# A change to a kernel

A Trainium2 kernel in raw Bass. Each change is traced through the code before it is run; then its result is given, and at the end why.

## The inputs

From the reference program:

~~~python
D_MODEL = 1024
BATCH = 1
SEQ = 1024
DEPTH = 1
DEC_BATCH = 8
DEC_SEQ = 1
PAST_LEN = 8192
PAGE_SIZE = 128
MIX_WIDTH = D_MODEL
A_WIDTH = 3 * MIX_WIDTH // 8
A_HEADS = 4
A_HEAD_DIM = A_WIDTH // A_HEADS
CHUNK = 128
B_WIDTH = 3 * MIX_WIDTH // 8
B_BLOCKS = 8
B_BLOCK_DIM = B_WIDTH // B_BLOCKS
CONV_WIDTH = 4
LRU_C = 8.0
C_WIDTH = MIX_WIDTH - A_WIDTH - B_WIDTH
C_HEADS = 4
C_HEAD_DIM = C_WIDTH // C_HEADS
N_MEM = 256
IN_WIDTH = 3 * A_WIDTH + 2 * B_WIDTH + 2 * C_WIDTH
EPS = 1e-6
kernel_name = "hymba_gmlp_rglru_memxattn_step"
_drawn_inputs = setup_inputs
def setup_inputs(seed: int = 0) -> dict:
    key = jax.random.key(seed)
    ks = jax.random.split(key, 32)
    f32 = jnp.float32
    nrm = lambda k, s, sc: jax.random.normal(k, s, f32) * sc
    a_init = jax.random.uniform(ks[20], (DEPTH, B_WIDTH), f32, 0.9, 0.999)
    return {
        "x_prompt": nrm(ks[0], (BATCH, SEQ, D_MODEL), 1.0),
        "x_sample": nrm(ks[1], (DEC_BATCH, DEC_SEQ, D_MODEL), 1.0),
        "mem_prompt": nrm(ks[2], (BATCH, N_MEM, D_MODEL), 1.0),
        "cache_mem_k": nrm(ks[3], (DEPTH, DEC_BATCH, N_MEM, C_HEADS, C_HEAD_DIM), 1.0),
        "cache_mem_v": nrm(ks[4], (DEPTH, DEC_BATCH, N_MEM, C_HEADS, C_HEAD_DIM), 1.0),
        "state_conv": nrm(ks[5], (DEPTH, DEC_BATCH, CONV_WIDTH - 1, B_WIDTH), 1.0),
        "state_h": nrm(ks[6], (DEPTH, DEC_BATCH, B_WIDTH), 0.5),
        "g_pre": 1.0 + nrm(ks[7], (DEPTH, D_MODEL), 0.02),
        "g_post": 1.0 + nrm(ks[8], (DEPTH, D_MODEL), 0.02),
        "w_in": nrm(ks[9], (DEPTH, D_MODEL, IN_WIDTH), D_MODEL ** -0.5),
        "w_out": nrm(ks[10], (DEPTH, MIX_WIDTH, D_MODEL), MIX_WIDTH ** -0.5),
        "g_v": 1.0 + nrm(ks[11], (DEPTH, A_WIDTH), 0.02),
        "w_s": nrm(ks[12], (DEPTH, A_HEADS, CHUNK, CHUNK), CHUNK ** -0.5),
        "b_s": 1.0 + nrm(ks[13], (DEPTH, A_HEADS, CHUNK), 0.02),
        "w_conv": nrm(ks[14], (DEPTH, CONV_WIDTH, B_WIDTH), CONV_WIDTH ** -0.5),
        "b_conv": nrm(ks[15], (DEPTH, B_WIDTH), 0.01),
        "w_a": nrm(ks[16], (DEPTH, B_BLOCKS, B_BLOCK_DIM, B_BLOCK_DIM), B_BLOCK_DIM ** -0.5),
        "b_a": nrm(ks[17], (DEPTH, B_WIDTH), 0.01),
        "w_x": nrm(ks[18], (DEPTH, B_BLOCKS, B_BLOCK_DIM, B_BLOCK_DIM), B_BLOCK_DIM ** -0.5),
        "b_x": nrm(ks[19], (DEPTH, B_WIDTH), 0.01),
        "lru_lambda": jnp.log(a_init) - jnp.log1p(-a_init),
        "g_mem": 1.0 + nrm(ks[21], (DEPTH, D_MODEL), 0.02),
        "w_mk": nrm(ks[22], (DEPTH, D_MODEL, C_WIDTH), D_MODEL ** -0.5),
        "w_mv": nrm(ks[23], (DEPTH, D_MODEL, C_WIDTH), D_MODEL ** -0.5),
    }
def setup_inputs(seed=0):
    import zlib
    import numpy as np
    out = dict(_drawn_inputs(seed))
    spreads = {}
    factors = {'g_post': 38.735,
     'g_v': 25.641,
     'b_s': 45.084,
     'b_a': 22.797,
     'b_x': 8.0,
     'g_mem': 20.508,
     'cache_mem_k': 3.904,
     'cache_mem_v': 3.118}
    for name, (base, spread) in spreads.items():
        noise = np.random.default_rng([zlib.crc32(name.encode()), seed]).standard_normal(out[name].shape)
        drawn = base * np.exp(spread * noise) if base else spread * noise
        out[name] = __import__('jax').numpy.asarray(drawn.astype(out[name].dtype))
    for name, factor in factors.items():
        out[name] = (out[name] * factor).astype(out[name].dtype)
    return out
~~~

## The kernel

This version passes the check below. Parts that the changes do not touch are left out, as marked.

~~~python
from contextlib import ExitStack
import numpy as np
import concourse.bass as bass
from concourse import mybir
F = mybir.dt.float32
R = mybir.dt.float32r
ALU = mybir.AluOpType
ACT = mybir.ActivationFunctionType
AX = mybir.AxisListType
P = 128
DM = 1024
NT, NS = 1024, 8
TT = NT + NS
KT = DM // P
NG = 3
GN = TT // NG
NCH = NT // P
LASTC = TT - P
EPS = 1e-6
NM, MT = 256, 2
NH, HD = 4, 64
AH, AD = 4, 96
AW = AH * AD
LRU_C = 8.0
T_Q, T_GC, T_XB, T_V, T_GA, T_GB, T_U, N_TILES = 0, 2, 4, 7, 10, 13, 16, 19
ATT0 = 4
PAR = {}
_at = 0
for _name, _n in (("g_pre", 8), ("g_mem", 8), ("w_conv", 12), ("b_conv", 3), ("b_a", 3), ("b_x", 3),
                  ("lam", 3), ("st_conv", 72), ("st_h", 24), ("b_s", 4)):
    PAR[_name] = _at
# ... lines 32 to 37 stand in the diff
        self.eng, self.sem, self.base, self.k = eng, sem, 0, 0
    def mark(self, ins):
        ins.then_inc(self.sem, 1)
        self.k += 1
    def wait(self):
        self.eng.wait_ge(self.sem, self.base + self.k)
    def link(self, ins):
        self.mark(ins)
        self.wait()
def build(nc, d):
    with ExitStack() as ctx:
        def sb(name, shape, dt=F):
            return ctx.enter_context(nc.sbuf_tensor(name, shape, dt))
        def sem(name):
            return ctx.enter_context(nc.semaphore(name))
# ... lines 53 to 70 stand in the diff
        ssv, rstdv = sb("ssv", [P, 36]), sb("rstdv", [P, 36])
        mx, negm = sb("mx", [P, 4]), sb("negm", [P, 4])
        sums, rsum = sb("sums", [P, 4]), sb("rsum", [P, 4])
        nba, nsp, lt = sb("nba", [P, 3]), sb("nsp", [P, 3]), sb("lt", [P, 6, 3])
        qb = sb("qb", [P, 2, NS, NH])
        sy, ry = sb("sy", [P, 4]), sb("ry", [P, 2])
# ... lines 77 to 97 stand in the diff
            if n in (0, 1, 7):
                return w_stage[:, n % 7, :], 16
            return (wo_early[:, n - 2, :] if n < 6 else zT[:, 0, 0:DM]), 16
        def pc(name, i=0, n=1):
            return par[:, PAR[name] + i:PAR[name] + i + n]
        par_in, rows_in, gatew_in, wsT_in, memn_in = map(sem, (
            "par_in", "rows_in", "gatew_in", "wsT_in", "memn_in"))
        memT_in = [sem(f"memT_in{i}") for i in range(4)]
        wm_in = [sem(f"wm_in{i}") for i in range(4)]
        xT_in = [sem(f"xT_in{k}") for k in range(KT)]
        w_in = [sem(f"w_in{i}") for i in range(2)]
        x_in = [sem(f"x_in{i}") for i in range(2)]
        c_in = [sem(f"cache_in{i}") for i in range(6)]
        wo_in = [sem(f"wo_in{i}") for i in range(KT)]
        gpost_in = sem("gpost_in")
        y_stored = [sem(f"y_stored{i}") for i in range(2)]
        kv_stored, conv_stored, h_stored, vs_stored = map(sem, (
            "kv_stored", "conv_stored", "h_stored", "vs_stored"))
        const_set, w_masked, wlo_done, qc_done, xsq_done, whi_done, xhi_done = map(sem, (
# ... lines 117 to 127 stand in the diff
        ixc_done, gbm_done = sem("ixc_done"), sem("gbm_done")
        q_done = sem("q_done")
        y_half, ysq_half, y_last = map(sem, ("y_half", "ysq_half", "y_last"))
        vsq_done, vsum_done, vroot_done, vms_done, vr_done, vn_done = map(sem, (
            "vsq_done", "vsum_done", "vroot_done", "vms_done", "vr_done", "vn_done"))
        gasig_done, ga_done, gar_done = map(sem, ("gasig_done", "ga_done", "gar_done"))
        sp_done, mix_done, mT_done, a_done = map(sem, ("sp_done", "mix_done", "mT_done", "a_done"))
        decay_done, rest_done, root_b_done, scan_done, placed = map(sem, (
            "decay_done", "rest_done", "root_b_done", "scan_done", "placed"))
        gbsig_done, b_done = map(sem, ("gbsig_done", "b_done"))
        qb_done, s1c_done, s2_done, snegm_done, sp_exp, sp_norm, s3_done, s3c_done, cs_done = map(sem, (
# ... lines 139 to 147 left out
        def _(sp):
            def load_w(m, slot):
                sp.dma_start(w_stage[:, slot, :], d["w_tiles"][m]).then_inc(w_in[slot], 16)
            def load_cache(n):
                if n >= 6:
                    sp.wait_ge(cache_read, n - 5)
                src = d["kcT"][n] if n < NS else d["vc"][n - NS]
# ... lines 155 to 161 left out
            for i in range(4):
                kk = slice(2 * i, 2 * i + 2)
# ... lines 164 to 244 left out
            for n in range(2):
                half = slice(n * 512, (n + 1) * 512)
# ... lines 247 to 255 left out
        def _(pe):
# ... lines 257 to 262 left out
            def gemm(m, g, slot):
                if g == 0:
                    pe.wait_ge(wlo_done, m + 1)
                pe.wait_ge(z_used, m * 3 + (g - 2))
                for k in range(KT):
                    last = parts(g, slot, k, slice(g * GN, (g + 1) * GN))
                last.then_inc(z_done, 1)
            pe.wait_ge(wlo_done, 1)
            for k in range(KT):
                pe.wait_ge(xlo_done, k + 1)
                for g in range(NG):
                    last = parts(g, 0, k, slice(g * GN, (g + 1) * GN))
                    if k == KT - 1:
                        last.then_inc(z_done, 1)
# ... lines 277 to 290 stand in the diff
                src = probs[:, c * P:(c + 1) * P] if c < NCH else probsT[:, 0:P]
# ... lines 292 to 298 stand in the diff
                for mt in range(MT):
# ... lines 300 to 317 stand in the diff
                    for b in range(2):
                        pe.wait_ge(p_done, s * 4 + (2 + 2 * b))
                        for n in range(4):
                            last = pe.transpose(ps[:, 5 + b, n * P:(n + 1) * P],
# ... lines 322 to 340 stand in the diff
                for gate in range(2):
                    n = (j * 3 + g) * 2 + gate
                    if n >= 3:
                        pe.wait_ge(gate_used, n - 2)
# ... lines 345 to 347 left out
                    cols, bank = slice(g * GN, (g + 1) * GN), 3 + n % 3
# ... lines 349 to 351 left out
                    for x, kin in pairs:
                        if kin != j:
                            r, c = (slice(96, 128), slice(0, 32)) if kin < j else (slice(0, 32), slice(96, 128))
                            last = pe.matmul(ps[c, bank, 0:GN], gate_w[r, gate, x, c], mixT[r, 3 + kin, cols],
                                             start=False, stop=True, skip_group_check=True)
                    last.then_inc(gate_done, 1)
            def col0(c):
                return min(c * P, LASTC)
# ... lines 360 to 378 stand in the diff
                    for t in range(2):
                        last = pe.matmul(ps[:, 5, mt * 32 + n * NH:mt * 32 + (n + 1) * NH],
                                         cache_ring[:, n % 6, t * NM + mt * P:t * NM + (mt + 1) * P],
                                         qb[:, t, n, :], start=(t == 0), stop=(t == 1))
                last.then_inc(cache_read, 1)
            def sample_values(n):
                part = NS + n
                pe.wait_ge(c_in[part % 6], 16 * (part // 6 + 1))
                for t in range(2):
                    at = (t * NS + n) * NH
# ... lines 389 to 393 left out
            pe.wait_ge(qb_done, 4)
            for g in range(NG):
                gemm(13, g, 1)
# ... lines 397 to 402 stand in the diff
                if g == 0:
                    pe.wait_ge(s1c_done, 1)
                    for mt in range(MT):
# ... lines 406 to 420 stand in the diff
                    pe.wait_ge(sp_norm, 1)
                    pe.wait_ge(gate_used, 12)
                    for mt in range(MT):
                        last = pe.matmul(ps[:, 5, mt * 32:(mt + 1) * 32], p_s[:, mt * P:(mt + 1) * P],
                                         ident[0:32, 0:32], start=True, stop=True)
# ... lines 426 to 435 stand in the diff
            for g in range(NG):
                gemm(16, g, 0)
                gates(2, g)
            pe.wait_ge(a_done, 9)
# ... lines 440 to 449 left out
                        last = product(u, k, n, x)
                last.then_inc(y_done, 1)
# ... lines 452 to 463 stand in the diff
                    pe.wait_ge(y_used, i * 2 + (v + 1))
                    project(i * 2 + (v + 2), 1 - v)
# ... lines 466 to 472 left out
        def _(act):
            own = Tally(act, act_own)
            def split_w(m, slot, arrived):
                act.wait_ge(w_in[slot], arrived)
                if not isinstance(m, int) or m >= 2:
                    act.wait_ge(z_done, m * 3 + (-3))
                act.activation(w_hi[:, slot, :], w_stage[:, slot, :], ACT.Copy).then_inc(whi_done, 1)
            def split_tile(m):
                split_w(m, m % 2, 16 * (m // 2 + 1))
            act.wait_ge(lam_done, 1)
            act.activation(lt[:, 1, :], lt[:, 0, :], ACT.Exp, scale=-1.0).then_inc(elam_done, 1)
            split_tile(0)
            act.wait_ge(par_in, 16)
            for k in range(KT):
                if k == 6:
# ... lines 488 to 493 stand in the diff
            for c in range(9):
                act.wait_ge(x_in[c % 2], 16 * (c // 2 + 1))
                if c:
                    act.wait_ge(xsq_done, c)
                act.activation(probsT[:, 0:DM], x_ring[:, c % 2, 0:DM], ACT.Square,
                               accum_out=ssq[:, c:c + 1]).then_inc(xsq_done, 1)
# ... lines 500 to 504 left out
            act.wait_ge(kvp_done, 1)
            act.wait_ge(rep_done, 1)
            for mt in range(MT):
                act.activation(kv[:, mt, :], ps[:, 3 + mt, :], ACT.Copy, scale=rstd[:, 9 + mt:10 + mt]).then_inc(kv_done, 1)
# ... lines 509 to 535 stand in the diff
                    act.wait_ge(gate_done, n + 1)
                    act.activation(dst[:, g * GN:(g + 1) * GN], ps[:, 3 + n % 3, 0:GN], ACT.Sigmoid,
                                   bias=pc(bias, j)).then_inc(gate_used, 1)
            def decay(j):
                act.wait_ge(gate_used, 6 * (j + 1))
                act.wait_ge(placed, 2 * j)
                act.activation(s_th, s_r, ACT.Tanh, scale=nsp[:, j:j + 1]).then_inc(decay_done, 1)
                act.activation(s_a2, s_r, ACT.Exp, scale=lt[:, 5, j:j + 1]).then_inc(decay_done, 1)
                act.wait_ge(decay_done, 3 * j + 2)
                act.activation(s_r, s_r, ACT.Exp, scale=nsp[:, j:j + 1]).then_inc(decay_done, 1)
            def place(j):
# ... lines 547 to 549 left out
                act.activation(mixT[:, 3 + j, :], s_th, ACT.Copy).then_inc(placed, 1)
                act.activation(h_last[:, j, :], s_th[:, NT - 1:TT], ACT.Copy).then_inc(placed, 1)
            def root_b(j):
# ... lines 553 to 559 stand in the diff
            act.wait_ge(pTp_done, 16)
            act.wait_ge(qb_done, 4)
            act.wait_ge(conv_done, 3)
            act.wait_ge(conv_stored, 48)
            for g in range(NG):
                gate_sigmoids(0, g)
                for c in range(3 * g, 3 * g + 3):
                    act.wait_ge(vt_done, c + 1)
# ... lines 568 to 589 left out
            act.activation(p_s, ps[0:32, 5, 0:NM], ACT.Exp, bias=sst[:, 1:2], scale=HD ** -0.5,
                           accum_out=sst[:, 2:3]).then_inc(sp_exp, 1)
            gate_sigmoids(1, 1)
            gate_sigmoids(1, 2)
            place(0)
            split_tile(16)
# ... lines 596 to 602 stand in the diff
                act.wait_ge(gbm_done, g)
                act.activation(s_sig, zT[:, 8 + g, :], ACT.Sigmoid).then_inc(gbsig_done, 1)
# ... lines 605 to 611 left out
            def split_o(c0, slot):
                act.activation(o_hi[:, slot, :].rearrange("p (k n) -> p k n", k=KT),
                               mixT[:, :, bass.ds(c0, P)], ACT.Copy).then_inc(ohi_done, 1)
            def y_stats(c, u):
# ... lines 616 to 622 stand in the diff
            act.wait_ge(z_done, 3 * (N_TILES - 1))
            act.wait_ge(c_done, NCH)
            act.wait_ge(b_done, 3)
            act.wait_ge(z_used, 3 * (N_TILES - 1) + 1)
            split_o(0, 1)
            act.wait_ge(z_done, 3 * N_TILES)
            for n, k in enumerate(K_ORDER):
                act.wait_ge(wo_in[n], 16)
                act.activation(wo_hi[:, k, 0:DM], wo_source(n)[0], ACT.Copy).then_inc(wohi_done, 1)
# ... lines 632 to 641 left out
            act.wait_ge(y_done, 7)
            split_o(LASTC, 1)
# ... lines 644 to 650 stand in the diff
        @block.gpsimd
        def _(pool):
            own = Tally(pool, pool_own)
            def low_w(m, slot):
                pool.wait_ge(whi_done, m + 1)
                pool.tensor_tensor(w_lo[:, slot, :], w_stage[:, slot, :], w_hi[:, slot, :].bitcast(F),
                                   ALU.subtract).then_inc(wlo_done, 1)
            own.link(pool.memset(ident[:, :], 0.0))
            pool.affine_select(out=ident[:, :], in_=ident[:, :], compare_op=ALU.not_equal, fill=1.0, base=0,
                               pattern=[[-1, P]], channel_multiplier=1).then_inc(const_set, 1)
# ... lines 661 to 666 stand in the diff
            pool.affine_select(out=wsT[:, :, :], in_=wsT[:, :, :], compare_op=ALU.is_ge, fill=0.0, base=0,
                               pattern=[[0, AH], [1, P]], channel_multiplier=-1).then_inc(w_masked, 1)
            low_w(4, 0)
            pool.wait_ge(q_done, 3)
# ... lines 671 to 677 stand in the diff
                pool.tensor_tensor(s_i, s_i, mixT[:, 3 + j, :], ALU.mult).then_inc(ixc_done, 1)
            low_w(13, 1)
# ... lines 680 to 682 left out
            for q, (c0, n) in enumerate(((0, 4), (4, 4), (8, 1))):
                pool.wait_ge(vr_done, q + 1)
                pool.tensor_tensor(v_tok[:, c0:c0 + n, :], v_tok[:, c0:c0 + n, :],
                                   rows[:, 0:AW].unsqueeze(1).broadcast_to([P, n, AW]), ALU.mult).then_inc(vn_done, 1)
# ... lines 687 to 718 left out
        def _(dve):
# ... lines 720 to 734 left out
            for k in range(KT):
                dve.wait_ge(xhi_done, k + 1)
                dve.scalar_tensor_tensor(x_lo[:, k, :], mixT[:, k, :], pc("g_pre", k), x_hi[:, k, :].bitcast(F),
                                         ALU.mult, ALU.subtract).then_inc(xlo_done, 1)
            for g in range(NG):
                raw(0, g, zT[:, 0, grp(g)])
            for i in range(4):
                kk = slice(2 * i, 2 * i + 2)
# ... lines 743 to 748 stand in the diff
            own.link(dve.tensor_scalar(lt[:, 3, :], lt[:, 1, :], 2.0, None, ALU.add))
            own.link(dve.reciprocal(lt[:, 4, :], lt[:, 3, :]))
            own.link(dve.tensor_tensor(lt[:, 3, :], lt[:, 4, :], lt[:, 1, :], ALU.mult))
# ... lines 752 to 761 left out
            dve.tensor_scalar(ssq[:, :], ssq[:, :], 1.0 / DM, EPS, ALU.mult, ALU.add).then_inc(ms_done, 1)
            dve.wait_ge(root_done, 1)
            own.link(dve.reciprocal(rstd[:, :], rstd[:, :]))
            dve.tensor_copy(probs[:, 0:NT].rearrange("p (c n) -> p c n", c=NCH),
                            rstd[:, 0:NCH].unsqueeze(2).broadcast_to([P, NCH, P])).then_inc(rep_done, 1)
            dve.tensor_copy(probsT[:, 0:P], rstd[:, 8:9].broadcast_to([P, P])).then_inc(rep_done, 1)
            for g in range(NG):
# ... lines 769 to 778 stand in the diff
                for hh in range(2):
                    r = slice(hh * HD, (hh + 1) * HD)
                    dve.tensor_copy(qb[r, t, :, 2 * t + hh], zT[r, t, NT:TT]).then_inc(qb_done, 1)
            for j, sig in enumerate((probs, probsT)):
                dve.wait_ge(gcsig_done, j + 1)
                dve.tensor_tensor(mixT[:, 6 + j, :], mixT[:, 6 + j, :], sig[:, :], ALU.mult).then_inc(gc_done, 1)
            dve.wait_ge(gc_done, 2)
            def attend(m, s, c0, dst, between=(None,) * 3):
                for hh in range(2):
                    dve.wait_ge(sc_done, s * 2 + (hh + 1))
                    own.mark(dve.tensor_reduce(mx[:, 2 * hh:2 * hh + 2],
                                               ps[:, 3 + hh, :].rearrange("p (t n) -> p t n", t=2), AX.X, ALU.max))
                own.wait()
                dve.tensor_scalar(negm[:, :], mx[:, :], -HD ** -0.5, None, ALU.mult).then_inc(negm_done, 1)
# ... lines 793 to 815 stand in the diff
                def tap(back):
                    w = pc("w_conv", 4 * j + 3 - back)
# ... lines 818 to 821 left out
                def first():
                    dve.wait_ge(z_used, 3 * (T_XB + j + 1))
# ... lines 824 to 828 left out
                def third():
                    own.wait()
# ... lines 831 to 837 stand in the diff
                attend(i + ATT0, i, i * P,
                       lambda g: zf[:, bass.ds(i * TT + (2 * TT + g * GN), GN)])
                assert own.k == per
# ... lines 841 to 883 left out
            for g in range(NG):
# ... lines 885 to 893 left out
                for c in range(3 * g, 3 * g + 3):
# ... lines 895 to 899 left out
                    else:
# ... lines 901 to 903 left out
                        dve.tensor_tensor(vc, vc, rows[:, AW + 4:AW + 8].unsqueeze(2).broadcast_to([P, AH, AD]),
                                          ALU.add).then_inc(mix_done, 1)
            dve.wait_ge(gar_done, 3)
            for g in range(NG):
                evac(15, g, zT[:, 10, grp(g)])
                for c in range(3 * g, 3 * g + 3):
# ... lines 910 to 916 stand in the diff
            def times_u(m, g):
                out = mixT[:, m - T_U, grp(g)]
                dve.wait_ge(z_done, 3 * m + g + 1)
                dve.tensor_tensor(out, ps[:, g, 0:GN], out, ALU.mult).then_inc(z_used, 1)
            dve.wait_ge(a_done, 9)
# ... lines 922 to 945 left out
            for n, k in enumerate(K_ORDER):
                dve.wait_ge(wohi_done, n + 1)
                dve.tensor_tensor(wo_lo[:, k, 0:DM], wo_source(n)[0], wo_hi[:, k, 0:DM].bitcast(F),
                                  ALU.subtract).then_inc(wo_done, 1)
            dve.wait_ge(gpost_in, 16)
            def finish(c, u, stored):
                dve.wait_ge(ysq_done, c + 1)
                dve.tensor_scalar(sy[:, u:u + 1], sy[:, u:u + 1], 1.0 / DM, EPS, ALU.mult, ALU.add).then_inc(yms_done, 1)
                dve.wait_ge(yroot_done, c + 1)
# ... lines 955 to 961 stand in the diff
                finish(c, 1 - c, 0)
            base = own.base + own.k
            with dve.Fori(0, 3) as i:
# ... lines 965 to 970 left out
            dve.tensor_scalar(sy[:, 1:2], sy[:, 1:2], 1.0 / DM, EPS, ALU.mult, ALU.add).then_inc(yms_done, 1)
            dve.wait_ge(yroot_done, 9)
            own.link(dve.reciprocal(ry[:, 1:2], ry[:, 1:2]))
            dve.wait_ge(y_stored[1], 16 * 4)
# ... lines 975 to 981 stand in the diff
         "o_h": [P, 3, 1 + NS], "o_vs": [NS, AW]}
def kernel(**inputs):
# ... lines 984 to 994 left out
    cols = np.concatenate([w_in[:, cuts[n]:cuts[n] + P * t] for n, t in order], axis=1)
# ... lines 996 to 1011 left out
        "memT": tiles(a["mem_prompt"][0].T),
        "w_mem": tiles(np.concatenate([a["w_mk"][0], a["w_mv"][0]], axis=1)),
# ... lines 1014 to 1031 left out
    for name, shape in _OUTS.items():
# ... lines 1033 to 1038 left out
    hh = r["o_h"].transpose(1, 0, 2).reshape(AW, 1 + NS)
# ... lines 1040 to 1044 left out
~~~

## The check

Each version is built for the chip and then run in the instruction-level simulator with its race detector on. The run must end, and the outputs must be finite and agree with the reference within bounds. A version can fail by a data race, a semaphore race, a deadlock, NaN or inf, wrong values, a read of memory that it has not written, or a refusal by the build. The simulator fills memory that was never written with NaN and refuses most reads of bytes that still belong to an earlier tile. The race detector takes semaphore waits and drains, with what follows from them, as order. Queue order serves between TensorE's matmuls and transposes, except in the row-tile case below; on another engine it does not order a compute instruction's write after an earlier compute instruction's read, whatever the distance. It also counts as data races, when nothing orders them, two engines on one PSUM bank and 32-partition quadrant, reads included; two matmuls from different row tiles of one tiling mode into one bank and quadrant; and two Pool instructions in which different Q7 cores both read or both write the same 16 partitions, the cores being counted from each operand's start partition. A wait on an engine's compute instruction covers its earlier compute instructions. Most reads of SBUF or PSUM bytes last written under another tensor's name are refused, padding included.

## Change 1, to the kernel above

~~~diff
--- before.py
+++ after.py
@@ -32,6 +32,7 @@
     _at += _n
 N_PAR = _at
 K_ORDER = [3, 4, 5, 6, 7, 0, 1, 2]
+MIX_BANKS = (6, 7, 4)
 GATE_PAIRS = [(0, 0), (1, 0), (0, 1), (1, 1), (2, 1), (1, 2), (2, 2)]
 class Tally:
     def __init__(self, eng, sem):
@@ -53,18 +54,14 @@
         x_hi, x_lo = sb("x_hi", [P, KT, TT], R), sb("x_lo", [P, KT, TT], R)
         w_stage = sb("w_stage", [P, 2, DM])
         w_hi, w_lo = sb("w_hi", [P, 2, DM], R), sb("w_lo", [P, 2, DM], R)
-        mixT = sb("mixT", [P, KT, TT])
-        zT = sb("zT", [P, 11, TT])
         rstdB = sb("rstdB", [P, TT])
-        probs, probsT = sb("probs", [P, TT]), sb("probsT", [P, TT])
+        probs = sb("probs", [P, TT])
         kv = sb("kv", [P, MT, 512])
-        kT = sb("kT", [P, 2, NM])
-        x_ring = sb("x_ring", [P, 2, TT])
+        small_T = sb("small_T", [P, 2, 64])
         rows = sb("rows", [P, AW + 8])
         gate_w = sb("gate_w", [P, 2, len(GATE_PAIRS), P])
         wsT = sb("wsT", [P, AH, P])
         ident = sb("ident", [P, P])
-        q_chunk = sb("q_chunk", [P, 2, 2, P])
         attn = sb("attn", [P, NM])
         par = sb("par", [P, N_PAR])
         ssq, rstd = sb("ssq", [P, 11]), sb("rstd", [P, 11])
@@ -77,21 +74,47 @@
         sst = sb("sst", [32, 4])
         h_last = sb("h_last", [P, 3, NS + 1])
         ps = ctx.enter_context(nc.psum_tensor("ps", [P, 8, 512], F))
+        with nc.sbuf_tensor("mixT", [P, KT, TT], F) as mixT, \
+             nc.sbuf_tensor("zT", [P, 11, TT], F) as zT, \
+             nc.sbuf_tensor("x_ring", [P, 2, TT], F) as x_ring, \
+             nc.sbuf_tensor("probsT", [P, TT], F) as probsT:
+            pass
+        MIX0, Z0 = 0, KT * TT
+        XR0 = Z0 + 11 * TT
+        PT0 = XR0 + 2 * TT
+        filled = 0
+        def over(name, at, shape):
+            nonlocal filled
+            if at > filled:
+                sb(f"gap_{name}", [P, at - filled])
+            filled = at + int(np.prod(shape[1:]))
+            return sb(name, shape, R)
+        memT_hi = over("memT_hi", MIX0, [P, KT, NM])
+        w_mem_hi = over("w_mem_hi", MIX0 + 2 * TT, [P, KT, 512])
+        memT_lo = over("memT_lo", Z0 + 2 * TT, [P, KT, NM])
+        w_mem_lo = over("w_mem_lo", Z0 + 4 * TT, [P, KT, 512])
+        k_hh = over("k_hh", Z0 + 8 * TT, [P, 2, 2, NM])
+        q_st = over("q_st", Z0 + 8 * TT + 1024, [P, 2, 2, 2, P])
+        probsT_lo = over("probsT_lo", Z0 + 8 * TT + 2048, [P, 1024])
+        v_hl = over("v_hl", XR0, [P, MT, NH, 2 * HD])
+        k_lo = over("k_lo", XR0 + 1024, [P, 2, NM])
+        probsT_hi = over("probsT_hi", PT0, [P, 1024])
         zf = zT[:, :, :].rearrange("p a b -> p (a b)")
         memT = zf[:, 2 * TT:2 * TT + KT * NM].rearrange("p (k m) -> p k m", k=KT)
         w_mem = zf[:, 4 * TT:4 * TT + KT * 512].rearrange("p (k m) -> p k m", k=KT)
         mem_nat = zf[:, 8 * TT:8 * TT + MT * DM].rearrange("p (k m) -> p k m", k=MT)
+        xf = x_ring[:, :, :].rearrange("p a b -> p (a b)")
         v_tok = zf[:, TT:TT + 9 * AW].rearrange("p (c n) -> p c n", c=9)
-        v_sq = x_ring[:, :, :].rearrange("p a b -> p (a b)")[:, 0:4 * AW].rearrange("p (c n) -> p c n", c=4)
+        v_sq = xf[:, 0:4 * AW].rearrange("p (c n) -> p c n", c=4)
         cache_ring = zf[:, 5 * TT:5 * TT + 6 * 512].rearrange("p (c n) -> p c n", c=6)
         wo_early = zf[:, TT:TT + 4 * DM].rearrange("p (c n) -> p c n", c=4)
         y_out = zf[:, 5 * TT:5 * TT + 2 * DM].rearrange("p (c n) -> p c n", c=2)
         g_post = zf[:, 7 * TT:7 * TT + DM]
         s_r, s_i, s_th = zT[:, 0, :], probs[:, :], probsT[:, :]
         s_a2, s_sig = x_ring[:, 0, :], x_ring[:, 1, :]
-        sT_s = kT[:, 0, 0:64]
+        sT_s = small_T[:, 0, :]
         p_s = kv[0:32, 0, 0:NM]
-        pT_s = kT[:, 1, 0:64].rearrange("p (m n) -> p m n", m=2)
+        pT_s = small_T[:, 1, :].rearrange("p (m n) -> p m n", m=2)
         o_hi, o_lo = w_hi, w_lo
         wo_hi, wo_lo = x_hi, x_lo
         def wo_source(n):
@@ -117,11 +140,14 @@
             "const_set", "w_masked", "wlo_done", "qc_done", "xsq_done", "whi_done", "xhi_done"))
         xlo_done, memg_done, ms_done, root_done, rep_done, rstdB_done = map(sem, (
             "xlo_done", "memg_done", "ms_done", "root_done", "rep_done", "rstdB_done"))
-        kvp_done, kv_done, kTp_done, kT_done = map(sem, ("kvp_done", "kv_done", "kTp_done", "kT_done"))
+        kvp_done, kv_done, kTp_done, khi_done, klo_done, vhi_done, vlo_done = map(sem, (
+            "kvp_done", "kv_done", "kTp_done", "khi_done", "klo_done", "vhi_done", "vlo_done"))
+        mhi_done, mlo_done, wmhi_done, wmlo_done = map(sem, ("mhi_done", "mlo_done", "wmhi_done", "wmlo_done"))
+        qhi_done = sem("qhi_done")
         z_done, z_used, rstdp_done = map(sem, ("z_done", "z_used", "rstdp_done"))
         gcsig_done, gc_done = map(sem, ("gcsig_done", "gc_done"))
-        sc_done, negm_done, p_done, pTp_done, pTa_done, pTb_done = map(sem, (
-            "sc_done", "negm_done", "p_done", "pTp_done", "pTa_done", "pTb_done"))
+        sc_done, negm_done, p_done, pTp_done, pThi_done, pTlo_done = map(sem, (
+            "sc_done", "negm_done", "p_done", "pTp_done", "pThi_done", "pTlo_done"))
         pv_done, attn_done, attnT_done, c_done = map(sem, ("pv_done", "attn_done", "attnT_done", "c_done"))
         lam_done, elam_done, nsp_done, conv_done = map(sem, ("lam_done", "elam_done", "nsp_done", "conv_done"))
         gate_done, gate_used, vt_done, vt_used = map(sem, ("gate_done", "gate_used", "vt_done", "vt_used"))
@@ -277,14 +303,17 @@
             for g in range(NG):
                 gemm(1, g, 1)
             for k in range(KT):
-                pe.wait_ge(memg_done, k // 2 + 1)
-                pe.wait_ge(wm_in[k // 2], 16)
+                pe.wait_ge(mlo_done, k // 2 + 1)
+                pe.wait_ge(wmlo_done, k // 2 + 1)
                 for mt in range(MT):
-                    last = pe.matmul(ps[:, 3 + mt, :], memT[:, k, mt * P:(mt + 1) * P], w_mem[:, k, :],
-                                     start=(k == 0), stop=(k == KT - 1))
+                    for n, (a, w) in enumerate(((memT_hi, w_mem_hi), (memT_lo, w_mem_hi),
+                                                (memT_hi, w_mem_lo))):
+                        last = pe.matmul(ps[:, 3 + mt, :], a[:, k, mt * P:(mt + 1) * P], w[:, k, :],
+                                         start=(k == 0 and n == 0), stop=(k == KT - 1 and n == 2))
             last.then_inc(kvp_done, 1)
             for g in range(NG):
                 gemm(2, g, 0)
+            gemm(3, 0, 1)
             pe.wait_ge(rep_done, 2)
             pe.wait_ge(const_set, 1)
             for c in range(9):
@@ -292,7 +321,7 @@
                 last = pe.transpose(ps[:, 5 + c // 4, (c % 4) * P:(c % 4 + 1) * P], src, ident[:, :])
                 if c >= 7:
                     last.then_inc(rstdp_done, 1)
-            gemm(3, 0, 1)
+            gemm(3, 1, 1)
             pe.wait_ge(kv_done, 2)
             pe.wait_ge(rstdB_done, 3)
             for t in range(2):
@@ -300,18 +329,20 @@
                     last = pe.transpose(ps[:, 5, t * NM + mt * P:t * NM + (mt + 1) * P],
                                         kv[:, mt, t * P:(t + 1) * P], ident[:, :])
             last.then_inc(kTp_done, 1)
-            gemm(3, 1, 1)
             gemm(3, 2, 1)
-            pe.wait_ge(kT_done, 1)
+            pe.wait_ge(khi_done, 4)
+            pe.wait_ge(klo_done, 2)
             with pe.Fori(0, 4) as i:
                 for u in range(2):
                     m, s = i * 2 + (ATT0 + u), i * 2 + u
-                    pe.wait_ge(qc_done, s + 1)
+                    pe.wait_ge(qc_done, s * 2 + 2)
                     for t in range(2):
                         for hh in range(2):
                             rows_h = slice(hh * HD, (hh + 1) * HD)
-                            last = pe.matmul(ps[:, 3 + hh, t * NM:(t + 1) * NM], q_chunk[rows_h, u, t, :],
-                                             kT[rows_h, t, :], start=True, stop=True)
+                            out = ps[:, 3 + hh, t * NM:(t + 1) * NM]
+                            pe.matmul(out, q_st[:, u, hh, t, :], k_hh[:, hh, t, :], start=True, stop=False)
+                            last = pe.matmul(out, q_st[rows_h, u, hh, t, :], k_lo[rows_h, t, :],
+                                             start=False, stop=True)
                             if t == 1:
                                 last.then_inc(sc_done, 1)
                     gemm(m, 0, u)
@@ -322,19 +353,22 @@
                                                 probs[:, (4 * b + n) * P:(4 * b + n + 1) * P], ident[:, :])
                         last.then_inc(pTp_done, 1)
                     gemm(m, 1, u)
-                    pe.wait_ge(pTa_done, s + 1)
-                    pe.wait_ge(pTb_done, s + 1)
+                    pe.wait_ge(vlo_done, 1)
                     for h in range(NH):
+                        if h % 2 == 0:
+                            pe.wait_ge(pTlo_done, s * 2 + (h // 2 + 1))
                         for mt in range(MT):
-                            n = 2 * h + mt
-                            last = pe.matmul(ps[:, 7, h * HD:(h + 1) * HD], probsT[:, n * P:(n + 1) * P],
-                                             kv[:, mt, 256 + h * HD:256 + (h + 1) * HD],
-                                             start=(mt == 0), stop=(mt == 1))
+                            pT = slice((2 * h + mt) * P, (2 * h + mt + 1) * P)
+                            pe.matmul(ps[:, 7, h * 2 * HD:(h + 1) * 2 * HD], probsT_hi[:, pT], v_hl[:, mt, h, :],
+                                      start=(mt == 0), stop=(mt == 1), skip_group_check=True)
+                            last = pe.matmul(ps[:, 7, h * 2 * HD:h * 2 * HD + HD], probsT_lo[:, pT],
+                                             v_hl[:, mt, h, 0:HD], start=False, stop=True,
+                                             skip_group_check=True)
                     last.then_inc(pv_done, 1)
                     gemm(m, 2, u)
                     pe.wait_ge(attn_done, s + 1)
                     for t in range(2):
-                        last = pe.transpose(ps[:, 7, 256 + t * P:256 + (t + 1) * P],
+                        last = pe.transpose(ps[:, 7, t * P:(t + 1) * P],
                                             attn[:, t * P:(t + 1) * P], ident[:, :])
                     last.then_inc(attnT_done, 1)
             def gates(j, g):
@@ -360,19 +394,22 @@
             pe.wait_ge(conv_done, 3)
             pe.wait_ge(gatew_in, 16)
             pe.wait_ge(p_done, 32)
-            pe.wait_ge(pTa_done, 8)
-            pe.wait_ge(pTb_done, 8)
-            pe.wait_ge(c_done, 8)
+            pe.wait_ge(pTlo_done, 16)
+            def v_transpose(c):
+                if c == 1:
+                    pe.wait_ge(c_done, 8)
+                if c >= 2:
+                    pe.wait_ge(vt_used, c - 1)
+                for j in range(3):
+                    last = pe.transpose(ps[:, 6 + c % 2, j * P:(j + 1) * P],
+                                        zT[:, 5 + j, col0(c):col0(c) + P], ident[:, :])
+                last.then_inc(vt_done, 1)
             for g in range(NG):
                 gemm(12, g, 0)
+                v_transpose(3 * g)
+                v_transpose(3 * g + 1)
                 gates(0, g)
-                for c in range(3 * g, 3 * g + 3):
-                    if c >= 2:
-                        pe.wait_ge(vt_used, c - 1)
-                    for j in range(3):
-                        last = pe.transpose(ps[:, 6 + c % 2, j * P:(j + 1) * P],
-                                            zT[:, 5 + j, col0(c):col0(c) + P], ident[:, :])
-                    last.then_inc(vt_done, 1)
+                v_transpose(3 * g + 2)
             def sample_scores(n):
                 pe.wait_ge(c_in[n % 6], 16 * (n // 6 + 1))
                 for mt in range(MT):
@@ -397,6 +434,13 @@
                 pe.wait_ge(gate_used, 6)
                 for n in range(3 * g, min(3 * g + 3, NS)):
                     sample_scores(n)
+            def spatial(c):
+                pe.wait_ge(vn_done, c // 4 + 1)
+                pe.wait_ge(vt_used if c < 2 else mix_done, 9 if c < 2 else c - 1)
+                for h in range(AH):
+                    last = pe.matmul(ps[:, 6 + c % 2, h * AD:(h + 1) * AD], wsT[:, h, :],
+                                     v_tok[:, c, h * AD:(h + 1) * AD], start=True, stop=True)
+                last.then_inc(sp_done, 1)
             pe.wait_ge(w_masked, 1)
             for g in range(NG):
                 gemm(14, g, 0)
@@ -406,15 +450,11 @@
                         last = pe.matmul(ps[0:32, 5, mt * P:(mt + 1) * P], sT_s[:, mt * 32:(mt + 1) * 32],
                                          ident[:, :], start=True, stop=True)
                     last.then_inc(s2_done, 1)
+                spatial(3 * g)
+                spatial(3 * g + 1)
                 gates(1, g)
-                for c in range(3 * g, 3 * g + 3):
-                    if c < NCH:
-                        pe.wait_ge(vn_done, c // 4 + 1)
-                        pe.wait_ge(vt_used if c < 2 else mix_done, 9 if c < 2 else c - 1)
-                        for h in range(AH):
-                            last = pe.matmul(ps[:, 6 + c % 2, h * AD:(h + 1) * AD], wsT[:, h, :],
-                                             v_tok[:, c, h * AD:(h + 1) * AD], start=True, stop=True)
-                        last.then_inc(sp_done, 1)
+                if g < 2:
+                    spatial(3 * g + 2)
             for g in range(NG):
                 gemm(15, g, 1)
                 if g == 1:
@@ -426,10 +466,12 @@
                     last.then_inc(s3_done, 1)
                 for c in range(3 * g, 3 * g + 3):
                     pe.wait_ge(mix_done, 9)
-                    if c >= 2:
-                        pe.wait_ge(a_done, c - 1)
+                    if c >= 3:
+                        pe.wait_ge(a_done, c - 2)
+                    elif c == 2:
+                        pe.wait_ge(gate_used, 12)
                     for j in range(3):
-                        last = pe.transpose(ps[:, 6 + c % 2, j * P:(j + 1) * P],
+                        last = pe.transpose(ps[:, MIX_BANKS[c % 3], j * P:(j + 1) * P],
                                             v_tok[:, c, j * P:(j + 1) * P], ident[:, :])
                     last.then_inc(mT_done, 1)
             pe.wait_ge(s3c_done, 1)
@@ -452,12 +494,12 @@
             def product(u, k, n, x):
                 ok, cols = slice(k * P, (k + 1) * P), slice(n * 512, (n + 1) * 512)
                 for part, (o, w) in enumerate(((o_hi, wo_hi), (o_hi, wo_lo), (o_lo, wo_hi))):
-                    last = pe.matmul(ps[:, 2 * u + n, :], o[:, u, ok], w[:, k, cols],
+                    last = pe.matmul(ps[:, 3 * u + n, :], o[:, u, ok], w[:, k, cols],
                                      start=(x == 0 and part == 0), stop=(x == KT - 1 and part == 2))
                 return last
-            pe.wait_ge(z_used, 3 * N_TILES)
             pe.wait_ge(gate_used, 18)
             project(0, 1, first=True)
+            pe.wait_ge(z_used, 3 * N_TILES)
             project(1, 0)
             with pe.Fori(0, 3) as i:
                 for v in range(2):
@@ -488,6 +530,13 @@
                     split_tile(1)
                 act.wait_ge(xT_in[k], 16)
                 act.activation(x_hi[:, k, :], mixT[:, k, :], ACT.Copy, scale=pc("g_pre", k)).then_inc(xhi_done, 1)
+            act.wait_ge(xlo_done, KT)
+            for i in range(4):
+                kk = slice(2 * i, 2 * i + 2)
+                act.wait_ge(memg_done, i + 1)
+                act.activation(memT_hi[:, kk, :], memT[:, kk, :], ACT.Copy).then_inc(mhi_done, 1)
+                act.wait_ge(wm_in[i], 16)
+                act.activation(w_mem_hi[:, kk, :], w_mem[:, kk, :], ACT.Copy).then_inc(wmhi_done, 1)
             act.wait_ge(memn_in, 16)
             for mt in range(MT):
                 own.link(act.activation(probsT[:, 0:DM], mem_nat[:, mt, :], ACT.Square, accum_out=ssq[:, 9 + mt:10 + mt]))
@@ -509,27 +558,49 @@
             for b, (a, n) in enumerate(((0, 512), (0, 512), (P - NS, NS))):
                 act.wait_ge(rstdp_done, 1 + b // 2)
                 act.activation(rstdB[:, b * 512:b * 512 + n], ps[:, 5 + b, a:a + n], ACT.Copy).then_inc(rstdB_done, 1)
+            act.wait_ge(kv_done, 2)
+            act.activation(v_hl[:, :, :, 0:HD], kv[:, :, 256:512].rearrange("p m (h n) -> p m h n", h=NH),
+                           ACT.Copy).then_inc(vhi_done, 1)
+            def split_q(c0, slot):
+                for hh in range(2):
+                    r = slice(hh * HD, (hh + 1) * HD)
+                    act.activation(q_st[r, slot, hh, :, :], zT[r, 0:2, bass.ds(c0, P)], ACT.Copy).then_inc(qhi_done, 1)
             act.wait_ge(kTp_done, 1)
-            act.activation(kT[:, :, :].rearrange("p a b -> p (a b)"), ps[:, 5, :], ACT.Copy).then_inc(kT_done, 1)
+            for src in range(2):
+                for hh in range(2):
+                    r, to = slice(hh * HD, (hh + 1) * HD), (hh + src) % 2
+                    act.activation(k_hh[to * HD:(to + 1) * HD, hh, :, :],
+                                   ps[r, 5, :].rearrange("p (t n) -> p t n", t=2), ACT.Copy).then_inc(khi_done, 1)
+            act.wait_ge(q_done, 2)
+            split_q(0, 0)
             split_tile(4)
             for j, sig in enumerate((probs, probsT)):
                 act.wait_ge(q_done, 3)
                 act.wait_ge(z_used, 3 * (T_GC + j + 1))
                 act.activation(sig[:, :], mixT[:, 6 + j, :], ACT.Sigmoid).then_inc(gcsig_done, 1)
             act.wait_ge(gc_done, 2)
-            with act.Fori(0, 4) as i:
-                for u in range(2):
-                    m, s = i * 2 + (ATT0 + u), i * 2 + u
-                    split_w(m + 1, 1 - u, i * 16 + 16 * (3 + u))
-                    act.wait_ge(negm_done, s + 1)
-                    for h in range(NH):
-                        t, hh = h // 2, h % 2
-                        n = hh * 2 + t
-                        act.activation(probs[:, h * NM:(h + 1) * NM], ps[:, 3 + hh, t * NM:(t + 1) * NM],
-                                       ACT.Exp, bias=negm[:, n:n + 1], scale=HD ** -0.5,
-                                       accum_out=sums[:, h:h + 1]).then_inc(p_done, 1)
-                    act.wait_ge(pTp_done, s * 2 + 1)
-                    act.activation(probsT[:, 0:512], ps[:, 5, :], ACT.Copy).then_inc(pTa_done, 1)
+            def attention(s):
+                act.wait_ge(negm_done, s + 1)
+                for h in range(NH):
+                    t, hh = h // 2, h % 2
+                    n = hh * 2 + t
+                    act.activation(probs[:, h * NM:(h + 1) * NM], ps[:, 3 + hh, t * NM:(t + 1) * NM],
+                                   ACT.Exp, bias=negm[:, n:n + 1], scale=HD ** -0.5,
+                                   accum_out=sums[:, h:h + 1]).then_inc(p_done, 1)
+                for b in range(2):
+                    act.wait_ge(pTp_done, s * 2 + (b + 1))
+                    act.activation(probsT_hi[:, b * 512:(b + 1) * 512], ps[:, 5 + b, :],
+                                   ACT.Copy).then_inc(pThi_done, 1)
+            split_tile(ATT0 + 1)
+            attention(0)
+            with act.Fori(0, 3) as i:
+                for v in range(2):
+                    split_q(i * (2 * P) + (v + 1) * P, 1 - v)
+                    split_w(i * 2 + (ATT0 + 2 + v), v, i * 16 + 64)
+                    attention(i * 2 + (v + 1))
+            split_q(7 * P, 1)
+            split_tile(12)
+            attention(7)
             def gate_sigmoids(j, g):
                 for gate, (dst, bias) in enumerate(((s_r, "b_a"), (s_i, "b_x"))):
                     n = (j * 3 + g) * 2 + gate
@@ -553,7 +624,7 @@
                 act.wait_ge(rest_done, j + 1)
                 act.activation(s_th, s_th, ACT.Sqrt, scale=-1.0).then_inc(root_b_done, 1)
             split_tile(13)
-            act.wait_ge(qc_done, NCH)
+            act.wait_ge(pv_done, NCH)
             for j in range(2):
                 act.wait_ge(z_used, 3 * (T_GA + j + 1))
                 act.activation(zT[:, 9 + j, :], mixT[:, j, :], ACT.Sigmoid).then_inc(gasig_done, 1)
@@ -596,7 +667,7 @@
             decay(1)
             root_b(1)
             act.wait_ge(s3_done, 1)
-            act.activation(kT[:, 1, 0:64], ps[:, 5, 0:64], ACT.Copy).then_inc(s3c_done, 1)
+            act.activation(small_T[:, 1, :], ps[:, 5, 0:64], ACT.Copy).then_inc(s3c_done, 1)
             split_tile(17)
             for g in range(NG):
                 act.wait_ge(z_used, 3 * (T_GB + g + 1))
@@ -616,7 +687,7 @@
                 act.wait_ge(y_done, c + 1)
                 if not isinstance(c, int) or c > 0:
                     act.wait_ge(ysq_done, c)
-                act.activation(probs[:, 0:DM].rearrange("p (a b) -> p a b", a=2), ps[:, 2 * u:2 * u + 2, :],
+                act.activation(probs[:, 0:DM].rearrange("p (a b) -> p a b", a=2), ps[:, 3 * u:3 * u + 2, :],
                                ACT.Square, accum_out=sy[:, u:u + 1]).then_inc(ysq_done, 1)
                 act.wait_ge(yms_done, c + 1)
                 act.activation(ry[:, u:u + 1], sy[:, u:u + 1], ACT.Sqrt).then_inc(yroot_done, 1)
@@ -644,7 +715,7 @@
             y_stats(7, 0)
             for n in range(2):
                 act.wait_ge(y_half, n + 1)
-                act.activation(probs[:, n * 512:(n + 1) * 512], ps[:, 2 + n, :], ACT.Square,
+                act.activation(probs[:, n * 512:(n + 1) * 512], ps[:, 3 + n, :], ACT.Square,
                                accum_out=sy[:, 2 + n:3 + n]).then_inc(ysq_half, 1)
             act.wait_ge(yms_done, 9)
             act.activation(ry[:, 1:2], sy[:, 1:2], ACT.Sqrt).then_inc(yroot_done, 1)
@@ -661,6 +732,11 @@
             pool.memset(qb[:, :, :, :], 0.0).then_inc(const_set, 1)
             pool.wait_ge(wlo_done, 1)
             low_w(1, 1)
+            for i in range(4):
+                kk = slice(2 * i, 2 * i + 2)
+                pool.wait_ge(wmhi_done, i + 1)
+                pool.tensor_tensor(w_mem_lo[:, kk, :], w_mem[:, kk, :], w_mem_hi[:, kk, :].bitcast(F),
+                                   ALU.subtract).then_inc(wmlo_done, 1)
             low_w(2, 0)
             low_w(3, 1)
             pool.wait_ge(wsT_in, 16)
@@ -671,7 +747,11 @@
             with pool.Fori(0, 4) as i:
                 for u in range(2):
                     m, s = i * 2 + (ATT0 + u), i * 2 + u
-                    pool.tensor_copy(q_chunk[:, u, :, :], zT[:, 0:2, bass.ds(i * (2 * P) + u * P, P)]).then_inc(qc_done, 1)
+                    pool.wait_ge(qhi_done, s * 2 + 2)
+                    for hh in range(2):
+                        r, to = slice(hh * HD, (hh + 1) * HD), slice((1 - hh) * HD, (2 - hh) * HD)
+                        pool.tensor_tensor(q_st[to, u, hh, :, :], zT[r, 0:2, bass.ds(i * (2 * P) + u * P, P)],
+                                           q_st[r, u, hh, :, :].bitcast(F), ALU.subtract).then_inc(qc_done, 1)
                     low_w(m + 1, 1 - u)
             def keep_xc(j):
                 pool.wait_ge(gate_used, 6 * (j + 1))
@@ -743,6 +823,9 @@
                 dve.wait_ge(memT_in[i], 16)
                 dve.tensor_tensor(memT[:, kk, :], memT[:, kk, :],
                                   pc("g_mem", 2 * i, 2).unsqueeze(2).broadcast_to([P, 2, NM]), ALU.mult).then_inc(memg_done, 1)
+                dve.wait_ge(mhi_done, i + 1)
+                dve.tensor_tensor(memT_lo[:, kk, :], memT[:, kk, :], memT_hi[:, kk, :].bitcast(F),
+                                  ALU.subtract).then_inc(mlo_done, 1)
             for g in range(NG):
                 raw(1, g, zT[:, 1, grp(g)])
             dve.wait_ge(elam_done, 1)
@@ -769,10 +852,19 @@
                 raw(2, g, mixT[:, 6, grp(g)])
             dve.wait_ge(rstdB_done, 3)
             dve.wait_ge(z_used, 9)
-            for tile in (mixT[:, 6, :], zT[:, 0, :], zT[:, 1, :]):
+            for tile in (zT[:, 0, :], zT[:, 1, :]):
                 dve.tensor_tensor(tile, tile, rstdB[:, :], ALU.mult).then_inc(q_done, 1)
+            dve.wait_ge(vhi_done, 1)
+            dve.tensor_tensor(v_hl[:, :, :, HD:2 * HD], kv[:, :, 256:512].rearrange("p m (h n) -> p m h n", h=NH),
+                              v_hl[:, :, :, 0:HD].bitcast(F), ALU.subtract).then_inc(vlo_done, 1)
+            dve.wait_ge(khi_done, 4)
+            for hh in range(2):
+                r = slice(hh * HD, (hh + 1) * HD)
+                dve.tensor_tensor(k_lo[r, :, :], ps[r, 5, :].rearrange("p (t n) -> p t n", t=2),
+                                  k_hh[r, hh, :, :].bitcast(F), ALU.subtract).then_inc(klo_done, 1)
             for g in range(NG):
                 evac(3, g, mixT[:, 7, grp(g)])
+            dve.tensor_tensor(mixT[:, 6, :], mixT[:, 6, :], rstdB[:, :], ALU.mult).then_inc(q_done, 1)
             dve.wait_ge(const_set, 2)
             dve.wait_ge(q_done, 3)
             for t in range(2):
@@ -793,23 +885,28 @@
                 if between[0]:
                     between[0]()
                 evac(m, 0, dst(0))
-                dve.wait_ge(pTp_done, s * 2 + 2)
-                dve.tensor_copy(probsT[:, 512:1024], ps[:, 6, :]).then_inc(pTb_done, 1)
+                for b in range(2):
+                    half = slice(b * 512, (b + 1) * 512)
+                    dve.wait_ge(pThi_done, s * 2 + (b + 1))
+                    dve.tensor_tensor(probsT_lo[:, half], ps[:, 5 + b, :], probsT_hi[:, half].bitcast(F),
+                                      ALU.subtract).then_inc(pTlo_done, 1)
                 dve.wait_ge(p_done, s * 4 + 4)
                 own.link(dve.reciprocal(rsum[:, :], sums[:, :]))
                 if between[1]:
                     between[1]()
                 evac(m, 1, dst(1))
                 dve.wait_ge(pv_done, s + 1)
-                dve.tensor_tensor(attn[:, :].rearrange("p (h n) -> p h n", h=NH),
-                                  ps[:, 7, 0:256].rearrange("p (h n) -> p h n", h=NH),
-                                  rsum[:, :].unsqueeze(2).broadcast_to([P, NH, HD]), ALU.mult).then_inc(attn_done, 1)
+                by_head = attn[:, :].rearrange("p (h n) -> p h n", h=NH)
+                both = ps[:, 7, :].rearrange("p (h n) -> p h n", h=NH)
+                own.link(dve.tensor_copy(by_head, both[:, :, HD:2 * HD]))
+                own.link(dve.tensor_tensor(by_head, both[:, :, 0:HD], by_head, ALU.add))
+                dve.tensor_tensor(by_head, by_head, rsum[:, :].unsqueeze(2).broadcast_to([P, NH, HD]), ALU.mult).then_inc(attn_done, 1)
                 if between[2]:
                     between[2]()
                 evac(m, 2, dst(2))
                 dve.wait_ge(attnT_done, s + 1)
                 cols = mixT[:, 6:8, bass.ds(c0, P)]
-                dve.tensor_tensor(cols, ps[:, 7, 256:512].rearrange("p (t n) -> p t n", t=2), cols,
+                dve.tensor_tensor(cols, ps[:, 7, 0:256].rearrange("p (t n) -> p t n", t=2), cols,
                                   ALU.mult).then_inc(c_done, 1)
             def convolve(j):
                 xb, xc = zT[:, 2 + j, :], mixT[:, 3 + j, :]
@@ -831,7 +928,7 @@
                     tap(3).then_inc(conv_done, 1)
                 return first, second, third
             base = own.k
-            per = 3
+            per = 5
             own.base, own.k = base, 0
             with dve.Fori(0, 3) as i:
                 own.base, own.k = i * per + base, 0
@@ -910,7 +1007,7 @@
                     dve.wait_ge(mT_done, c + 1)
                     n, a = (P, 0) if c < NCH else (NS, P - NS)
                     dve.tensor_tensor(mixT[:, 0:3, c * P:c * P + n],
-                                      ps[:, 6 + c % 2, 0:AW].rearrange("p (j n) -> p j n", j=3)[:, :, a:a + n],
+                                      ps[:, MIX_BANKS[c % 3], 0:AW].rearrange("p (j n) -> p j n", j=3)[:, :, a:a + n],
                                       mixT[:, 0:3, c * P:c * P + n], ALU.mult).then_inc(a_done, 1)
             rest(1)
             scan(1)
@@ -955,7 +1052,7 @@
                 own.link(dve.reciprocal(ry[:, u:u + 1], ry[:, u:u + 1]))
                 if not isinstance(stored, int) or stored:
                     dve.wait_ge(y_stored[u], stored)
-                dve.scalar_tensor_tensor(y_out[:, u, :].rearrange("p (a b) -> p a b", a=2), ps[:, 2 * u:2 * u + 2, :],
+                dve.scalar_tensor_tensor(y_out[:, u, :].rearrange("p (a b) -> p a b", a=2), ps[:, 3 * u:3 * u + 2, :],
                                          ry[:, u:u + 1], g_post.rearrange("p (a b) -> p a b", a=2),
                                          ALU.mult, ALU.mult).then_inc(y_used, 1)
             for c in range(2):
@@ -975,7 +1072,7 @@
             dve.wait_ge(x_in[1], 16 * 9)
             for n in range(2):
                 half = slice(n * 512, (n + 1) * 512)
-                own.link(dve.scalar_tensor_tensor(y_out[:, 1, half], ps[:, 2 + n, :], ry[:, 1:2], g_post[:, half],
+                own.link(dve.scalar_tensor_tensor(y_out[:, 1, half], ps[:, 3 + n, :], ry[:, 1:2], g_post[:, half],
                                                   ALU.mult, ALU.mult))
                 dve.tensor_tensor(y_out[:, 1, half], y_out[:, 1, half], x_ring[:, 1, half], ALU.add).then_inc(y_last, 1)
 _OUTS = {"o_y": [TT, DM], "o_kv": [P, MT, 512], "o_conv": [P, 3, 3 + NS], "o_st": [P, 72],
~~~

### Trace

1. Hunks in order.
- `MIX_BANKS = (6, 7, 4)`.
- `kT` and `q_chunk` go, `small_T` comes; `mixT`, `zT`, `x_ring`, `probsT` are freed and overlaid by nine float32r names through `over`.
- New semaphores: `khi/klo/vhi/vlo/mhi/mlo/wmhi/wmlo/qhi/pThi/pTlo_done`.
- PE: three-part memory matmuls, banks 3, 4; `gemm(3, 0/1)` earlier; two-part scores; PV over all of bank 7; `attn` transposes to bank 7, 0:256.
- PE: `v_transpose`, `spatial` reordered around `gates`; mix transposes on `MIX_BANKS`; projection on banks `3*u+n`; `z_used` wait moved.
- ACT: hi splits of memory, v, k, q, probsT; loop peeled; `pv_done` replaces `qc_done`; bank renames.
- Pool: `w_mem_lo`; q low part written to the opposite 64 partitions.
- DVE: lo parts, third `q_done` later, two more links, `per = 5`, bank renames.

2. Overlay, in floats, TT = 1032. `memT_hi` 0..2048 and `w_mem_hi` 2064..6160 lie in `mixT` 0..5 (ends 6192). `memT_lo`, `w_mem_lo` sit exactly on `memT`, `w_mem` and are written in place. `k_hh`, `q_st`, `probsT_lo` take 3072 of the 3096 floats of `zT` 8..10. `v_hl`, `k_lo` take 1536 of `x_ring`'s 2064. Total space shrinks by 3584 bytes per partition.

3. Are old readers finished? `act.wait_ge(xlo_done, KT)` precedes the writes over `mixT`, and `xlo` follows `xhi`. `mem_nat` reads are under `own.link`. `probsT_hi` is first written after `act.wait_ge(gc_done, 2)`. `zT[:, 9 + j]` is rewritten after `pv_done` 8, which covers all score and PV reads. The last `x_ring` square (c = 8) is covered by `act.wait_ge(kv_done, 2)` before the `v_hl` write, since the `kv` copies that raise it come later on ACT.

4. Start-up cycle? DVE: `memg_done` i+1, then `mhi_done` i+1; ACT waits `memg_done` i+1 and raises `mhi_done`. Pool waits `wmhi_done` after `low_w(1, 1)`, so `gemm(1)` is not held. `gemm(3, 0, 1)` needs `z_used` 7 (`raw(2, 0)`, whose own wait is `z_done` 7) and `wlo_done` 4. `split_tile(3)` is not in ACT's printed lines after `kvp_done`, so it does not depend on `rstdp_done`. No cycle shows.

5. ACT loop counts. i=0: `split_q(128, 1)`, `split_w(6, 0, 64)`, `attention(1)`, then `split_q(256, 0)`, `split_w(7, 1, 64)`. `16*(m//2+1)` is 64 for both. i=2: tiles 10, 11, value 96, matching. `qhi_done` and `qc_done` reach 16. DVE tally: two marks, one reciprocal link, two new links give 5, equal to `per`.

6. Scores. `k_hh[:, hh]` holds head hh's hi part in both halves (src 0 and 1); `q_st[:, u, hh]` holds hi on rows r, lo on rows `to`. The sum is hi·hi + lo·hi + hi·lo. The 64-row matmuls into bank 3 always use rows 0-63, into bank 4 rows 64-127, so no bank sees two row tiles of that mode. `start=True` at t=1 comes after the t=0 pair is complete. `split_q(s)` reuses the slot of s-2 after `attention(s-1)` waited `negm_done` s, which follows those scores.

7. PV and banks 5-7. Head h owns columns 128h..128h+128; the only `start` is its first matmul and heads run in sequence, so cleared bits harm nothing. DVE reads bank 5+b after `pThi_done`, hence after ACT. Bank 5's k reads end before `pe.wait_ge(klo_done, 2)`. PV of s+1 waits `pTlo_done`, a DVE instruction later than `c_done` of s, which frees bank 7.

8. New Pool pair, operands counted from their start partition. hh=0 reads partitions 0-63 and writes `q_st[64:128]`, all with cores 0-3. hh=1 reads 64-127 and writes 0-63, again cores 0-3. Between the two, reads are disjoint and writes are disjoint. All operands are SBUF and both inputs share a start partition; on an output starting elsewhere than the inputs the Trainium skill does not say.

9. Neighbours on Pool. `low_w` spans 128 partitions: core 4 reads and writes 64-79. hh=0 writes 64-79 with core 0; hh=1 reads 64-79 with core 0. The check counts different cores both reading or both writing the same 16 partitions as a race unless ordered. The old `tensor_copy` began at partition 0 on both operands and had no such pair. The Trainium skill's "GPSIMD Engine Reference" states that consecutive Pool instructions are no barrier between cores.

10. Is the pair ordered, s=0, backwards? Before it stands `low_w(4, 0)` (`wlo_done` 5), then waits on `q_done` 3 and `qhi_done` 2. `q_done` 3 follows `evac(3, 2)`, whose `gemm(3)` waited `wlo_done` 4 only. `qhi_done` 2 is raised before `split_tile(4)` on ACT, so it cannot follow `low_w(4)`. The printed waiter for `wlo_done` 5 is `gemm(4, 0)`, after `qc_done` 2. `low_w(4, 0)` and hh=0 both write 64-127 from different cores with no printed order.

11. Forwards. `low_w(5, 1)` follows hh=1 with only `whi_done` 6. `split_tile(5)` waits `w_in` and `z_done` 12, tiles 0..3, all issued before `pe.wait_ge(qc_done, 2)`; the ACT waits `z_used` 12 and `gc_done` 2 also lie upstream. The guard of the tile-5 load is left out. In general `low_w(m+1)` follows `z_done` 3m, which precedes the wait for `qc_done` 2s+2. At s=3, m=7: `z_done` 21 against `qc_done` 8, unordered; at s=7, m=11: `z_done` 33 against 16, likewise. Pool never waits on `qc_done` or `wlo_done` in the loop. The conflict recurs every trip.

12. Remaining places. `v_transpose(0)` takes bank 6 after `pTlo_done` 16, c=1 bank 7 after `c_done` 8; c=4 needs `vt_used` 3, reachable within g=0 on ACT. `spatial` covers c = 0..7; DVE's matching lines are left out. Mix chunk c reuses the bank of c-3 at `a_done` c-2. Bank 4 at c=2 waits `gate_used` 12. Does `gates(2, 0)` (n=13, bank 4) hit DVE's read at c=8? PE first waits `s3c_done`, raised after `root_b(1)`, which waits `rest_done` 2, and `rest(1)` follows the `a_done` loop. `project(0, 1)` uses banks 3, 4 after `gate_used` 18; banks 0, 1 stay behind `z_used` 57.

13. Weighing. Counts, banks and arithmetic hold. The one fault found is the partition-shifted Pool subtraction beside full-width `low_w`, present on every schedule because no semaphore chain links them, first met at s=0. A refusal of the shifted Pool output, or an overlay misplaced by alignment, cannot be shown from the printed lines. The forecast is a data race.

Verdict before the run: it fails with a data race (chance of passing: 27 in 100).

### Result

The version failed with a data race.

~~~text
RaceCondition: Serialization hazard (Pool instruction with Q7 core 4 writing SBUF partitions 64-79 then Pool instruction with Q7 core 0 writing SBUF partitions 64-79): the earlier instruction is Pool instruction #17 and engine Pool is only synchronized with Pool instructions through #15 when the current instruction issues; two Q7 cores both reading, or both writing, the same 16 SBUF partitions at the same time can corrupt data and hang the Pool engine (seen on trn2 hardware). Make the Pool engine wait for the earlier instruction's completion before it issues the current one.
Earlier instruction:
I-2534 :  PL TensorTensor wait:S[whi_done]>=5 out=[dt.float32r@w_lo_set:[[2048, 128], [1, 1024]]] in=[dt.float32@w_stage_set:[[2048, 128], [1, 1024]], dt.float32@w_hi_set:[[2048, 128], [1, 1024]]] op=AluOpType.subtract  update:S[wlo_done]++1
Current instruction:
I-2548 :  PL TensorTensor out=[dt.float32r@q_st_set+65536:[[1024, 64], [1, 256]]] in=[dt.float32@zT_set:R[Pool_tmp_2553][[11352, 64], [1032, 2], [1, 128]], dt.float32@q_st_set:[[1024, 64], [1, 256]]] op=AluOpType.subtract  update:S[qc_done]++1
~~~

## Trying a fix

Steps 8 to 11 found this. `low_w(4, 0)` is I-2534, with `whi_done` 5, writing 64-79 on core 4. The `hh=0` subtraction is I-2548, writing `q_st[64:128]` there on core 0. Pool is synchronized through #15 only, not #17. A repair needs Pool waits on both sides of each pair.

~~~diff
--- before.py
+++ after.py
@@ -749,8 +749,10 @@
                     m, s = i * 2 + (ATT0 + u), i * 2 + u
                     pool.wait_ge(qhi_done, s * 2 + 2)
+                    pool.wait_ge(wlo_done, m + 1)
                     for hh in range(2):
                         r, to = slice(hh * HD, (hh + 1) * HD), slice((1 - hh) * HD, (2 - hh) * HD)
                         pool.tensor_tensor(q_st[to, u, hh, :, :], zT[r, 0:2, bass.ds(i * (2 * P) + u * P, P)],
                                            q_st[r, u, hh, :, :].bitcast(F), ALU.subtract).then_inc(qc_done, 1)
+                    pool.wait_ge(qc_done, s * 2 + 2)
                     low_w(m + 1, 1 - u)
             def keep_xc(j):
~~~

Before pair s, `low_w(m, ...)` has been issued and brings `wlo_done` to m + 1; after it, `qc_done` is 2s + 2. Both waits count increments that Pool issued earlier or, for `wlo_done` 1, had already waited for, so they add no cycle between engines. At s=7 they read 12 and 16, and the wait on 16 also covers Pool work after the loop. The pair itself needs no wait. The remaining risk is a fault in the overlay or in left-out lines that the first race hid. Chance of passing: 77 in 100.

The patched version passed the check.

The run confirms that these two waits leave the check nothing to report; the patched version was not run on a chip. They cure the fault, since each orders by the completion of the earlier Pool instruction. The `qc_done` wait was not tested alone. The patch gives up the overlap between a `low_w` and the subtractions beside it, and keeps the whole change. It passed with no wait between `hh=0` and `hh=1`. The printed lines show no other place to mend.

## Why change 1 failed

The rule comes from the check and the message: two Pool instructions may not both write, or both read, the same 16 partitions from different Q7 cores without a wait or an explicit drain that orders them, cores being counted from each operand's start partition. In the kernel before the change, `low_w` had as its neighbour in the loop a `tensor_copy` starting at partition 0, so the cores matched. The message reports that such a pair can corrupt data and hang the Pool engine, as seen on trn2 hardware.

The trace in hindsight. Step 10 decided it: it names `low_w(4, 0)` and the hh=0 write, the pair in the message, by the rule taken up in step 9. Step 1 is false in "nine float32r names": `over` is called ten times. Step 11's second pair rested on the left-out guard of the weight load; the patched version orders that pair, but no run showed it failing. Step 12 (DVE side of `spatial`) also rested on left-out lines. The doubts of steps 8 and 13 are settled for the build and simulator only: the shifted Pool output was accepted, and the patched version keeps it and the overlay unchanged.

To carry over. When a change adds a Pool instruction with an operand that starts at a partition other than 0, count the cores from each operand's start and compare its reads and its writes with the Pool instructions before and after it. Each pair in which different cores both read, or both write, the same 16 partitions must be ordered by the completion of the earlier instruction, by a Pool wait that covers it, by a chain of waits that follows from it or by an explicit Pool drain between the two, even across different tensors.
